# A change to a kernel

A Trainium2 kernel in Tile for eight cores. Each change is traced through the code before it is run; then its result is given, and at the end why.

## The inputs

From the reference program:

~~~python
D_MODEL = 1024
BATCH = 1
SEQ = 1024
DEPTH = 2
N_META = 16
CHUNK = 64
N_PAD = (-N_META) % CHUNK
DN_HEADS = 4
DN_HEAD_DIM = 128
DN_WIDTH = DN_HEADS * DN_HEAD_DIM
SC_GROUPS = 4
SC_WIDTH = D_MODEL - DN_WIDTH
MIX_WIDTH = DN_WIDTH + SC_WIDTH
DN_CONV = 3
SC_CONV = 3
D_FF = ((-(-8 * D_MODEL // 3) + 255) // 256) * 256
RMS_EPS = 1e-6
L2_EPS = 1e-6
IN_SIZES = (3 * DN_WIDTH, DN_WIDTH, 2 * DN_HEADS, 2 * DN_HEADS, SC_WIDTH, SC_WIDTH, SC_WIDTH)
IN_WIDTH = 4 * DN_WIDTH + 4 * DN_HEADS + 3 * SC_WIDTH
kernel_name = "hymba_gdn_shortconv_encoder"
_drawn_inputs = setup_float32
def setup_float32(seed: int = 0) -> dict:
    key = jax.random.key(0)
    ks = jax.random.split(key, 16)
    f32 = jnp.float32
    x = jax.random.normal(ks[0], (BATCH, SEQ, D_MODEL), f32)
    meta_tokens = jax.random.normal(ks[1], (N_META, D_MODEL), f32)
    norm1_w = 1.0 + 0.01 * jax.random.normal(ks[2], (DEPTH, D_MODEL), f32)
    w_in = jax.random.normal(ks[3], (DEPTH, D_MODEL, IN_WIDTH), f32) * D_MODEL ** -0.5
    conv_qkv_w = jax.random.normal(ks[4], (DEPTH, DN_CONV, 3 * DN_WIDTH), f32) * DN_CONV ** -0.5
    a_log = jnp.log(jax.random.uniform(ks[5], (DEPTH, 2, DN_HEADS), f32, minval=1.0, maxval=16.0))
    dt = jnp.exp(jax.random.uniform(ks[6], (DEPTH, 2, DN_HEADS), f32,
                                    minval=math.log(1e-3), maxval=math.log(1e-1)))
    dt_bias = dt + jnp.log(-jnp.expm1(-dt))
    dn_norm_w = 1.0 + 0.01 * jax.random.normal(ks[7], (DEPTH, DN_HEAD_DIM), f32)
    sc_conv_w = jax.random.normal(ks[8], (DEPTH, SC_CONV, SC_WIDTH), f32) * SC_CONV ** -0.5
    w_out = jax.random.normal(ks[9], (DEPTH, MIX_WIDTH, D_MODEL), f32) * MIX_WIDTH ** -0.5
    norm2_w = 1.0 + 0.01 * jax.random.normal(ks[10], (DEPTH, D_MODEL), f32)
    w_gate_up = jax.random.normal(ks[11], (DEPTH, D_MODEL, 2 * D_FF), f32) * D_MODEL ** -0.5
    w_down = jax.random.normal(ks[12], (DEPTH, D_FF, D_MODEL), f32) * D_FF ** -0.5
    final_norm_w = 1.0 + 0.01 * jax.random.normal(ks[13], (D_MODEL,), f32)
    return {"x": x, "meta_tokens": meta_tokens, "norm1_w": norm1_w, "w_in": w_in,
            "conv_qkv_w": conv_qkv_w, "a_log": a_log, "dt_bias": dt_bias,
            "dn_norm_w": dn_norm_w, "sc_conv_w": sc_conv_w, "w_out": w_out,
            "norm2_w": norm2_w, "w_gate_up": w_gate_up, "w_down": w_down,
            "final_norm_w": final_norm_w}
def setup_float32(seed=0):
    import zlib
    import numpy as np
    out = dict(_drawn_inputs(seed))
    spreads = {}
    factors = {'meta_tokens': 2.865,
     'norm1_w': 3.116,
     'dn_norm_w': 8.0,
     'norm2_w': 6.153,
     'final_norm_w': 5.486}
    for name, (base, spread) in spreads.items():
        noise = np.random.default_rng([zlib.crc32(name.encode()), seed]).standard_normal(out[name].shape)
        drawn = base * np.exp(spread * noise) if base else spread * noise
        out[name] = __import__('jax').numpy.asarray(drawn.astype(out[name].dtype))
    for name, factor in factors.items():
        out[name] = (out[name] * factor).astype(out[name].dtype)
    return out
def setup_inputs():
    return {k: jnp.asarray(v).astype(jnp.bfloat16) for k, v in setup_float32(0).items()}
~~~

## The kernel

This version passes the check below. Parts that the changes do not touch are left out, as marked.

~~~python
import contextlib
import ml_dtypes
import numpy as np
import concourse.bass as bass
from concourse import mybir
from concourse.kernels.custom_comms.operand import DstId, remote_transfer
from concourse.libnrt import PhysicalAddress, get_dma_mask_from_physical, logical_to_physical_core_id
ACT = mybir.ActivationFunctionType
ALU = mybir.AluOpType
BF = mybir.dt.bfloat16
F32 = mybir.dt.float32
ALLC = ("core_a", "core_b", "hbm")
GROUPS = [list(range(8))]
NT = 130
NO = 132
NB = 10
DQ = 4
DFF = 2816
EPS = 1e-6
def input_shard_spec():
    return {"x": (None, ALLC, None), "meta_tokens": (ALLC, None)}
def _tables():
    P, F = np.meshgrid(np.arange(128), np.arange(128), indexing="ij")
# ... lines 24 to 41 left out
def kernel(tc, ins, outs):
    nc = tc.nc
    with contextlib.ExitStack() as es:
        _body(tc, nc, nc.vector, nc.scalar, nc.gpsimd, nc.tensor, ins, outs, es)
def _body(tc, nc, V, S, G, T, ins, outs, es):
# ... lines 47 to 55 left out
    def ps(shape, dt=F32):
        return pp.tile(shape, dt, name="ps", tag="ps")
    def pfl(shape, dt=F32):
        return pf.tile(shape, dt, name="pf", tag="pf")
    def ct(shape, dt, name, tag=None):
        return cp.tile(shape, dt, name=name, tag=tag or name)
    def order(later, earlier):
        tc.add_manual_dep(later.ins, earlier.ins.name,
                          mybir.DependencyInfo(mybir.DependencyClass.NoSync, mybir.DependencyReason.DATA),
                          reason="engine order")
    def chain(seq):
        for a, b in zip(seq, seq[1:]):
            order(b, a)
# ... lines 69 to 81 left out
    def load_wba(eng, l):
        eng.dma_start(out=wba[l][:], in_=ins["w_in"][l][:, 2048:2064].rearrange("(k p) c -> p k c", p=128))
# ... lines 84 to 108 left out
    def wdma(out, in_):
        i = nc.sync.dma_start(out=out, in_=in_)
        if gates:
            tc.add_manual_dep(i.ins, gates.pop().ins.name,
                              mybir.DependencyInfo(mybir.DependencyClass.Sync, mybir.DependencyReason.DATA), reason="exchange first")
        if len(wq_dma) >= DQ:
            tc.add_manual_dep(i.ins, wq_dma[-DQ].ins.name,
                              mybir.DependencyInfo(mybir.DependencyClass.Sync, mybir.DependencyReason.DATA), reason="queue depth")
        wq_dma.append(i)
    def load_cols(src, c0, n):
        t = wp.tile([128, 4096], BF, name="w", tag="w")
        v = t[:, 0:8 * n].rearrange("p (k c) -> p k c", c=n)
        sv = src[:, c0:c0 + n].rearrange("(k p) c -> p k c", p=128)
        for q in range(4):
            wdma(v[:, q * 2:q * 2 + 2], sv[:, q * 2:q * 2 + 2])
        return v
    def load_rows(src, r0, nk):
        t = wp.tile([128, 4096], BF, name="w", tag="w")
        v = t[:, 0:nk * 1024].rearrange("p (k c) -> p k c", c=1024)
        sv = src[r0:r0 + nk * 128, :].rearrange("(k p) c -> p k c", p=128)
        for q in range(nk):
            wdma(v[:, q], sv[:, q])
        return v
# ... lines 132 to 160 left out
    G.memset(rg[:, 8], 0.0)
    G.memset(qkvc[:, :, 8], 0.0)
    G.memset(ob[:], 0.0)
    identf = ct([128, 128], F32, "identf")
    V.tensor_copy(identf[:], ident)
    identh = ct([128, 128], F32, "identh")
    V.tensor_scalar(identh[:], ident, 1.0 / 16, None, ALU.mult)
    h = ct([128, 8, NT], F32, "h")
    hw = ct([128, 8, NT], BF, "hw")
    xn = ct([128, 8, NT], BF, "xn")
    sq = ct([128, 8, NT], BF, "sq")
    pn = ct([128, 16], F32, "pn")
    pc = ct([128, 68], F32, "pc")
    n1w = [pn[:, l * 8:l * 8 + 8] for l in range(2)]
    n2w = [pc[:, l * 8:8 + l * 8] for l in range(2)]
    fnw = pc[:, 16:24]
    dnw = [pc[:, 24 + l:25 + l] for l in range(2)]
    scw = [pc[:, 26 + l * 12:38 + l * 12] for l in range(2)]
    cw = [pc[:, 50 + l * 9:59 + l * 9] for l in range(2)]
    def prep(m0, n, w, N, eng=V):
        S.activation(sq[:, m0:m0 + n, 0:N], h[:, m0:m0 + n, 0:N], ACT.Square)
        i = eng.tensor_tensor(hw[:, m0:m0 + n, 0:N], h[:, m0:m0 + n, 0:N], w[:, m0:m0 + n].unsqueeze(2).broadcast_to([128, n, N]), ALU.mult)
        return i
    eA = ct([128, 2], F32, "eA")
    i_eA = S.activation(eA[:], adt[:], ACT.Exp)
    dtb = ct([128, 2, 8], F32, "dtb")
    V.tensor_scalar(dtb[:].rearrange("p l j -> p (l j)"), dtt[:], 16.0, None, ALU.mult)
    negA = ct([128, 2, 9], F32, "negA")
    for l in range(2):
        V.tensor_scalar(negA[:, l], valid, eA[:, l:l + 1], -1.0, ALU.mult, ALU.mult)
    p = ps([128, 16])
    T.matmul(p[:], lhsT=nrow[:], rhs=ident[0:16, 0:16], start=True, stop=True)
    V.tensor_copy(pn[:], p[:])
    p = ps([128, 8, 2])
    for k in range(8):
        T.matmul(p[:, k], lhsT=mt[:, k * 128:(k + 1) * 128], rhs=ident[0:2, 0:2], start=True, stop=True)
    V.tensor_copy(h[:, :, 128:130], p[:])
    def warm(n, after=None):
        p = pfl([128, 4, 128])
        for _ in range(n):
            i = T.matmul(p[:], lhsT=zeros[:], rhs=zeros[:].unsqueeze(1).broadcast_to([128, 4, 128]), start=True, stop=True)
            if after is not None:
                order(i, after)
    warm(4)
    for k4 in range(2):
        p = ps([128, 4, 128])
        for k in range(4):
            T.matmul(p[:, k], lhsT=xt[:, (k4 * 4 + k) * 128:(k4 * 4 + k + 1) * 128], rhs=ident, start=True, stop=True)
        V.tensor_copy(h[:, k4 * 4:k4 * 4 + 4, 0:128], p[:])
        i_hw = prep(k4 * 4, 4, n1w[0], NT)
    def seed(x, shape, name):
        yi = sp.tile(shape, mybir.dt.int32, name=name + "i", tag=name + "i")
        V.tensor_scalar(yi[:], x.bitcast(mybir.dt.int32), -0.5, float(0x5F3759DF), ALU.mult, ALU.add)
        return yi[:].bitcast(F32)
    def rsqrt_step(x, shape, name, out=None):
        y = seed(x, shape, name)
        t = sp.tile(shape, F32, name=name + "t", tag=name + "t")
        V.tensor_tensor(t[:], y, y, ALU.mult)
        w = sp.tile(shape, F32, name=name + "w", tag=name + "w")
        V.tensor_tensor(w[:], t[:], x, ALU.mult)
        ys = sp.tile(shape, F32, name=name + "s", tag=name + "s")
        V.tensor_scalar(ys[:], y, -5.0 / 16, None, ALU.mult)
        q = sp.tile(shape, F32, name=name + "q", tag=name + "q")
        V.scalar_tensor_tensor(q[:], w[:], -21.0 / 5, w[:], ALU.add, ALU.mult)
        q2 = sp.tile(shape, F32, name=name + "r", tag=name + "r")
        V.scalar_tensor_tensor(q2[:], q[:], 7.0, w[:], ALU.add, ALU.mult)
        if out is None:
            out = sp.tile(shape, F32, name=name + "y", tag=name + "y")[:]
        V.scalar_tensor_tensor(out, q2[:], -7.0, ys[:], ALU.add, ALU.mult)
        return out
    def rsqrt_cols(cols, name):
        ys = [seed(x, [x.shape[0], 1], f"{name}{j}") for j, x in enumerate(cols)]
        for c in (3.0, 12.0):
            ts = []
            for j, x in enumerate(cols):
                t = sp.tile([x.shape[0], 1], F32, name=f"{name}t{j}", tag=f"{name}t{j}")
                V.tensor_scalar(t[:], ys[j], x, ys[j], ALU.mult, ALU.mult)
                ts.append(t)
            for j, x in enumerate(cols):
                yn = sp.tile([x.shape[0], 1], F32, name=f"{name}y{j}", tag=f"{name}y{j}")
                V.scalar_tensor_tensor(yn[:], ts[j][:], -c, ys[j], ALU.add, ALU.mult)
                ys[j] = yn[:]
        return ys
    def stats(N):
        p = ps([128, 2])
        for k in range(8):
            T.matmul(p[:, 0:1], lhsT=sq[:, k, 0:128], rhs=ones_m[:], start=(k == 0), stop=(k == 7))
        if N == NT:
            for k in range(8):
                T.matmul(p[0:2, 1:2], lhsT=sq[:, k, 128:130], rhs=ones_m[:], start=(k == 0), stop=(k == 7))
        V.tensor_scalar(nx[:, 0:1], p[:, 0:1], EPS, None, ALU.add)
        cols = [nx[:, 0:1]]
        if N == NT:
            V.tensor_scalar(nx[0:2, 1:2], p[0:2, 1:2], EPS, None, ALU.add)
            cols.append(nx[0:2, 1:2])
        return rsqrt_cols(cols, "n")
    def replicate(ys, N, after=None):
        p = ps([128, NT])
        i = T.matmul(p[:, 0:128], lhsT=ys[0].broadcast_to([128, 128]), rhs=identh[:], start=True, stop=True)
        if after is not None:
            order(i, after)
        if N == NT:
            T.matmul(p[:, 128:130], lhsT=ys[1].broadcast_to([2, 128]), rhs=identh[0:2, 0:2], start=True, stop=True)
        r = sp.tile([128, NT], F32, name="rep", tag="rep")
        V.tensor_copy(r[:, 0:N], p[:, 0:N])
        return r
    def make_xn(rep, N, eng=V):
        return eng.tensor_tensor(xn[:, :, 0:N], hw[:, :, 0:N], rep[:, 0:N].unsqueeze(1).broadcast_to([128, 8, N]), ALU.mult)
    last_silu = None
    i_exp = []
    pool_last = []
    def silu(out, in_):
        nonlocal last_silu
        i = S.activation(out, in_, ACT.Silu)
        for e in i_exp:
            order(i, e)
        last_silu = i
        return i
    def layer(l):
        nonlocal last_silu, i_exp
        N2 = NT if l == 0 else 128
        w_in = ins["w_in"][l]
        wq = [None] * 3
        for t in (1, 0, 2):
            wq[t] = load_cols(w_in, t * 512, 512)
        wsc = [None] * 3
        for i in (1, 2):
            wsc[i] = load_cols(w_in, 2064 + i * 512, 512)
        def sm(shape, name, dt=F32, tag=None):
            return sp.tile(shape, dt, name=name, tag=tag or name, bufs=1)
        if l == 0:
            p = ps([128, 68])
            T.matmul(p[:], lhsT=prow[:], rhs=ident[0:68, 0:68], start=True, stop=True)
            V.tensor_copy(pc[:], p[:])
        dg = sm([128, 9, 128], "dg", BF)
        i_dg = G.tensor_tensor(dg[:], ident.unsqueeze(1).broadcast_to([128, 9, 128]), cw[l].unsqueeze(2).broadcast_to([128, 9, 128]), ALU.mult)
        dsp = sm([128, 1], "dsp")
        if l == 0:
            order(S.activation(dsp[:], ones_f[:, 0:1], ACT.Sqrt), i_eA)
        rbk = sm([128, 8, NT], "rbk", BF, "osum")
        rb = sm([128, 8, 2, NT], "rb", BF)
        block1 = contextlib.ExitStack()
        cc = block1.enter_context(tc.collective(replica_groups=GROUPS, shared_outs=[rg[:], rbk[:], rb[:]], sems=3))
        p = ps([128, NT])
        for k in range(8):
            T.matmul(p[:], lhsT=ones_c[:], rhs=sq[:, k, :], start=(k == 0), stop=(k == 7))
        pcol = ps([128, 2])
        for k in range(8):
            T.matmul(pcol[:, 0:1], lhsT=sq[:, k, 0:128], rhs=ones_m[:], start=(k == 0), stop=(k == 7))
        for k in range(8):
            T.matmul(pcol[0:2, 1:2], lhsT=sq[:, k, 128:130], rhs=ones_m[:], start=(k == 0), stop=(k == 7))
        rep = sp.tile([128, NT], F32, name="rep", tag="rep")
        i_sr = S.activation(rep[:], p[:], ACT.Sqrt, scale=1.0 / 1024, bias=epsc[:])
        i_rp = V.reciprocal(rep[:], rep[:])
        sc = sm([128, 2], "sc")
        y = []
        for j, r in ((0, 128), (1, 2)):
            i_sp = S.activation(sc[0:r, j:j + 1], pcol[0:r, j:j + 1], ACT.Sqrt, scale=1.0 / 256, bias=eps16[0:r])
            order(i_sp, i_sr)
            order(V.reciprocal(sc[0:r, j:j + 1], sc[0:r, j:j + 1]), i_rp)
            y.append(sc[0:r, j:j + 1])
        order(S.activation(dsp[:], ones_f[:, 0:1], ACT.Softplus), i_sp)
        p = ps([128, 2, 16])
        for k in range(8):
            T.matmul(p[:, 0], lhsT=hw[:, k, 0:128], rhs=wba[l][:, k], start=(k == 0), stop=(k == 7))
        for k in range(8):
            T.matmul(p[0:2, 1], lhsT=hw[:, k, 128:130], rhs=wba[l][:, k], start=(k == 0), stop=(k == 7))
        gsx = sp.tile([128, 8, 2], F32, name="gsx", tag="gsx")
        gsm = sp.tile([2, 8, 2], F32, name="gsm", tag="gsm")
        ga = sp.tile([128, 2, 8], F32, name="ga", tag="ga")
        V.scalar_tensor_tensor(ga[:, 0], p[:, 0, 8:16], y[0], dtb[:, l], ALU.mult, ALU.add)
        V.scalar_tensor_tensor(ga[0:2, 1], p[0:2, 1, 8:16], y[1], dtb[0:2, l], ALU.mult, ALU.add)
        S.activation(gsx[:, :, 1], ga[:, 0], ACT.Softplus, scale=1.0 / 16)
        i_sm = S.activation(gsm[:, :, 1], ga[0:2, 1], ACT.Softplus, scale=1.0 / 16)
        V.tensor_scalar(gsx[:, :, 0], p[:, 0, 0:8], y[0], None, ALU.mult)
        V.tensor_scalar(gsm[:, :, 0], p[0:2, 1, 0:8], y[1], None, ALU.mult)
        order(S.activation(dsp[:], ones_f[:, 0:1], ACT.Exp), i_sm)
        inc = cc.remote_dma_broadcast_einops(rgx, gsx[:], remote_sem=cc.sems[0], rearrange="R p S f -> S p R f")
        inc += cc.remote_dma_broadcast_einops(rg[0:16, 8], gsm[:], remote_sem=cc.sems[0], rearrange="R p S f -> S (R p) f")
        cc.wait_inc(cc.sems[0], inc, acquire=[rg[:]])
        xk = sm([128, 8, NT], "xk", BF)
        xqv = sm([128, 8, 2, NT], "xs", BF)
        pk = [ps([128, 2, NT]) for _ in range(2)]
        for h0 in (0, 2):
            for i in range(2):
                for k in range(8):
                    i_kp = T.matmul(pk[h0 // 2][:, i], lhsT=wq[1][:, k, (h0 + i) * 128:(h0 + i + 1) * 128], rhs=hw[:, k, :], start=(k == 0), stop=(k == 7))
        for h0 in (0, 2):
            V.tensor_tensor(xk[:, h0:h0 + 2], pk[h0 // 2][:], rep[:].unsqueeze(1).broadcast_to([128, 2, NT]), ALU.mult)
            i_xk = V.tensor_copy(xk[:, 4 + h0:6 + h0], xk[:, h0:h0 + 2])
        inc = cc.remote_dma_broadcast_einops(rbk[:], xk[:], remote_sem=cc.sems[1], rearrange="R p S f -> S p R f")
        cc.wait_inc(cc.sems[1], inc, acquire=[rbk[:]])
        def qv(hd, pool=ps):
            p = pool([128, 2, NT])
            mms = []
            for i, t in enumerate((0, 2)):
                for k in range(8):
                    mms.append(T.matmul(p[:, i], lhsT=wq[t][:, k, hd * 128:(hd + 1) * 128], rhs=hw[:, k, :], start=(k == 0), stop=(k == 7)))
            e = V.tensor_tensor(xqv[:, hd], p[:], rep[:].unsqueeze(1).broadcast_to([128, 2, NT]), ALU.mult)
            order(e, i_xk)
            S.activation(xqv[:, hd + 4], xqv[:, hd], ACT.Copy)
            return mms, e
        def qv_send():
            inc = cc.remote_dma_broadcast_einops(
                rb[:].rearrange("p r t f -> p r (t f)"), xqv[:].rearrange("p r t f -> p r (t f)"),
                remote_sem=cc.sems[2], rearrange="R p S f -> S p R f")
            cc.wait_inc(cc.sems[2], inc, acquire=[rb[:]])
            block1.close()
        pe, dv, ac = [], [], []
        qm, qe = [], []
        order(make_xn(rep, NT, G), cc.triggers[-1])
        for hd in range(2):
            mms, e = qv(hd)
            qm.append(mms)
            qe.append(e)
            pe += mms[0], mms[-1]
        eb = sm([128, 9], "eb")
        i_eb = S.activation(eb[:], rg[:, :, 0], ACT.Exp, scale=-1.0 / 16)
        g = sm([128, 9], "g")
        i_g = V.tensor_tensor(g[:], rg[:, :, 1], negA[:, l], ALU.mult)
        beta = sm([128, 9], "beta")
        V.tensor_scalar(eb[:], eb[:], 1.0, None, ALU.add)
        i_beta = V.reciprocal(beta[:], eb[:])
        pg = ps([128, 2, 9])
        pe.append(T.matmul(pg[:, 0], lhsT=tri, rhs=g[:], start=True, stop=True))
        pe.append(T.matmul(pg[:, 1], lhsT=ones_f[:], rhs=g[:], start=True, stop=True))
        Gc = sm([128, 2, 9], "Gc")
        dv += qe[0], qe[1], i_g, V.tensor_copy(Gc[:], pg[:]), i_beta
        eG = sm([128, 2, 9], "eG")
        ac += i_eb, S.activation(eG[:], Gc[:], ACT.Exp)
        gl = eG[:, 1]
        ekd = sm([128, 9], "ekd")
        i_ekd = V.tensor_tensor(ekd[:], Gc[:, 1], Gc[:, 0], ALU.subtract)
        i_ekx = S.activation(ekd[:], ekd[:], ACT.Exp)
        D = sm([128, 9, 128], "D", BF)
        eGr = sm([128, 9, 128], "eGr", BF)
        Dm = sm([128, 9, 128], "Dm", BF)
        Du = sm([128, 9, 128], "Du", BF)
        XA = sm([128, 9, 128], "XA", BF)
        XQ = sm([128, 9, 128], "XQ", BF)
        V.tensor_copy(mbk[:, 1:17].rearrange("p (r two) -> p r two", two=2), rbk[:, :, 128:130])
        i_mbk = V.tensor_copy(mbk[:, 17:18], rbk[:, 0, 0:1])
        gates.append(i_mbk)
        dec = []
        for c0, n in ((0, 4), (4, 4), (8, 1)):
            p = ps([128, n, 128])
            mms = [T.matmul(p[:, i], lhsT=g[:, c0 + i:c0 + i + 1].broadcast_to([128, 128]), rhs=tri, start=True, stop=True) for i in range(n)]
            if c0 > 0:
                i_eGr = S.activation(eGr[:, c0:c0 + n], p[:], ACT.Exp)
            df = sp.tile([128, 4, 128], F32, name="df", tag="df")
            i_df = V.tensor_tensor(df[:, 0:n], p[:], Gc[:, 0, c0:c0 + n].unsqueeze(2).broadcast_to([128, n, 128]), ALU.subtract)
            if c0 == 0:
                i_ab = V.scalar_tensor_tensor(df[:, 0:n], df[:, 0:n], -1.0, df[:, 0:n], ALU.mult, ALU.min)
            else:
                i_ab = S.activation(df[:, 0:n], df[:, 0:n], ACT.Abs)
            i_D = S.activation(D[:, c0:c0 + n], df[:, 0:n], ACT.Exp, scale=1.0 if c0 == 0 else -1.0)
            if c0 == 0:
                i_eGr = S.activation(eGr[:, c0:c0 + n], p[:], ACT.Exp)
            i_Du = V.tensor_tensor(Du[:, c0:c0 + n], D[:, c0:c0 + n], up.unsqueeze(1).broadcast_to([128, n, 128]), ALU.mult)
            dec.append(dict(pe=[mms[0], mms[-1]], sub=i_df, ab=i_ab, D=i_D, eGr=i_eGr, Du=i_Du))
        i_exp = [i_eb, i_ekx] + [d[k] for d in dec for k in ("D", "eGr")]
        box = {"proj": []}
        edge = sp.tile([128, 16], BF, name="edge", tag="edge")
        eall = sp.tile([128, 8, 16], BF, name="eall", tag="eall")
        pcs = sm([128, 4, 134], "pcs", BF)
        cs = sm([128, 4, NT], "cs", BF)
        bs = sm([128, 4, NT], "bs", BF)
        zs = sm([128, 4, NT], "zs", BF)
        mix = sm([128, 8, NT], "mix", BF, "xk")
        MG = ((0, 3), (3, 3), (6, 2))
        def proj1(p, i, w, o):
            for k in range(8):
                mm = T.matmul(p[:, i], lhsT=w[:, k, o * 128:(o + 1) * 128], rhs=xn[:, k, :], start=(k == 0), stop=(k == 7))
                box["proj"].append(mm)
                if k == 0:
                    order(mm, box["mm"])
        oall = sm([128, 8, NO], "oall", BF)
        block2 = contextlib.ExitStack()
        def f_c(i0, i):
            if i == 0:
                box["pc"] = pfl([128, 2, NT])
            proj1(box["pc"], i, wsc[1], i0 + i)
            if i == 1:
                S.activation(cs[:, i0:i0 + 2], box["pc"][:], ACT.Copy)
        def f_h(i0, i):
            if i == 0:
                box["ph"] = pfl([128, 2, NT])
            p = box["ph"]
            proj1(p, i, wsc[2], i0 + i)
            if i == 1:
                V.tensor_tensor(pcs[:, i0:i0 + 2, 5:133], cs[:, i0:i0 + 2, 0:128], p[:, :, 0:128], ALU.mult)
                V.tensor_tensor(pcs[:, i0:i0 + 2, 1:3], cs[:, i0:i0 + 2, 128:130], p[:, :, 128:130], ALU.mult)
                if i0 == 2:
                    send_edge()
        def send_edge():
            ev = edge[:].rearrange("p (t e) -> p t e", e=4)
            V.tensor_copy(ev[:, :, 0:2], pcs[:, :, 1:9].rearrange("p t (a b) -> p t a b", b=4)[:, :, :, 0])
            V.tensor_copy(ev[:, :, 2:3], pcs[:, :, 2:3])
            V.tensor_copy(ev[:, :, 3:4], pcs[:, :, 132:133])
            cc2 = block2.enter_context(tc.collective(replica_groups=GROUPS, shared_outs=[eall[:], oall[:]], sems=2))
            inc = cc2.remote_dma_broadcast_einops(eall[:], edge[:], remote_sem=cc2.sems[0], repeat="R p f -> S p R f")
            cc2.wait_inc(cc2.sems[0], inc, acquire=[eall[:]])
            box["cc2"] = cc2
        def halo():
            er = eall[:].rearrange("p r (t k a) -> p k t a r", t=4, k=2)
            G.tensor_copy(first[:, :, 0:16].rearrange("p t (a r) -> p t a r", a=2), er[:, 0])
            G.tensor_copy(last[:, :, 1:17].rearrange("p t (a r) -> p t a r", a=2), er[:, 1])
            lv_ = last[:, :, 0:16].rearrange("p t (a r) -> p t a r", a=2)
            rv_ = first[:, :, 1:17].rearrange("p t (a r) -> p t a r", a=2)
            G.tensor_copy(pcs[:, :, 0:8].rearrange("p t (a b) -> p t a b", b=4)[:, :, :, 0:1], lv_[:, :, :, bass.ds(pid, 1)])
            for a, col in ((0, 3), (1, 133)):
                G.tensor_copy(pcs[:, :, col:col + 1], rv_[:, :, a, bass.ds(pid, 1)])
        fill = []
        def f_b(i0, i):
            if i == 0:
                box["p"] = pfl([128, 2, NT])
            proj1(box["p"], i, wsc[0], i0 + i)
            if i == 1:
                S.activation(bs[:, i0:i0 + 2], box["p"][:], ACT.Copy)
        def z_mm(j):
            hd, k = divmod(j, 8)
            if j % 16 == 0:
                box["z"] = ps([128, 2, NT])
            pq.append(T.matmul(box["z"][:, hd % 2], lhsT=wz[:, k, hd * 128:(hd + 1) * 128], rhs=xn[:, k, :], start=(k == 0), stop=(k == 7)))
            if j % 16 == 15:
                silu(zs[:, hd - 1:hd + 1], box["z"][:])
                if hd == 3:
                    V.tensor_scalar(zs[:], zs[:], dnw[l], None, ALU.mult)
        i_mix = []
        def f_sc(i0):
            p = pfl([128, 2, 132])
            for i in range(2):
                for kk in range(3):
                    T.matmul(p[:, i], lhsT=dgs[:, kk * 4 + i0 + i], rhs=pcs[:, i0 + i, kk:kk + 132], start=(kk == 0), stop=(kk == 2))
            i_mix.append(V.tensor_tensor(mix[:, 4 + i0:6 + i0, 0:128], p[:, :, 4:132], bs[:, i0:i0 + 2, 0:128], ALU.mult))
            V.tensor_tensor(mix[:, 4 + i0:6 + i0, 128:130], p[:, :, 0:2], bs[:, i0:i0 + 2, 128:130], ALU.mult)
        for i0 in (0, 2):
            for f in (f_c, f_h):
                for i in range(2):
                    fill.append(lambda f=f, i0=i0, i=i: f(i0, i))
        for i0 in (0, 2):
            for i in range(2):
                fill.append(lambda i0=i0, i=i: f_b(i0, i))
        def filler(cnt=1):
            n0 = len(box["proj"])
            for _ in range(cnt):
                if fill:
                    fill.pop(0)()
            return box["proj"][n0:]
        def recv_qv():
            for t in range(2):
                V.tensor_copy(mb[:, t, 1:17].rearrange("p (r two) -> p r two", two=2), rb[:, :, t, 128:130])
            V.tensor_copy(mb[:, :, 17:18], rb[:, 0, :, 0:1])
        def silu2(out, p, n):
            th = sp.tile([128, 4, 128], F32, name="th", tag="th")
            tv = th[:].rearrange("p a b -> p (a b)")[:, 0:n]
            i_th = S.activation(tv, p, ACT.Tanh, scale=0.5)
            i_exp.append(i_th)
            return i_th, V.scalar_tensor_tensor(out, tv, 1.0, p, ALU.add, ALU.mult)
        def conv_meta_k():
            p = pfl([128, 16])
            mms = [T.matmul(p[:], lhsT=dg[:, kk * 3 + 1], rhs=mbk[:, kk:kk + 16], start=(kk == 1), stop=(kk == 2)) for kk in (1, 0, 2)]
            return mms, silu2(qkvc[:, 1, 8, 0:16], p[:], 16)
        def conv_meta_qv():
            p = ps([128, 2, 16])
            for i, t in enumerate((0, 2)):
                for kk in (1, 0, 2):
                    T.matmul(p[:, i], lhsT=dg[:, kk * 3 + t], rhs=mb[:, i, kk:kk + 16], start=(kk == 1), stop=(kk == 2))
            for i, t in enumerate((0, 2)):
                silu(qkvc[:, t, 8, 0:16], p[:, i])
        def conv(c0, t):
            src = rbk[:] if t == 1 else rb[:, :, t // 2]
            p = pfl([128, 4, 128])
            mm = T.matmul(p[:], lhsT=dg[:, 3 + t], rhs=src[:, c0:c0 + 4, 0:128], start=True, stop=False)
            if t != 1:
                order(mm, box["mm"])
            T.matmul(p[:, :, 1:128], lhsT=dg[:, t], rhs=src[:, c0:c0 + 4, 0:127], start=False, stop=False)
            if c0 == 0:
                T.matmul(p[:, 0, 0:1], lhsT=dg[:, t], rhs=src[:, 7, 129:130], start=False, stop=False)
                T.matmul(p[:, 1:4, 0:1], lhsT=dg[:, t], rhs=src[:, 0:3, 127:128], start=False, stop=False)
            else:
                T.matmul(p[:, :, 0:1], lhsT=dg[:, t], rhs=src[:, c0 - 1:c0 + 3, 127:128], start=False, stop=False)
            n = 4 if c0 == 0 else 3
            T.matmul(p[:, 0:n, 127:128], lhsT=dg[:, 6 + t], rhs=src[:, c0 + 1:c0 + 1 + n, 0:1], start=False, stop=False)
            m2 = T.matmul(p[:, :, 0:127], lhsT=dg[:, 6 + t], rhs=src[:, c0:c0 + 4, 1:128], start=False, stop=True)
            if t == 1:
                return [mm, m2], silu2(qkvc[:, 1, c0:c0 + 4].rearrange("p a b -> p (a b)"), p[:].rearrange("p a b -> p (a b)"), 512)
            else:
                silu(qkvc[:, t, c0:c0 + 4], p[:])
        dgs = sm([128, 12, 128], "dgs", BF)
        i_dgs = G.tensor_tensor(dgs[:], ident.unsqueeze(1).broadcast_to([128, 12, 128]), scw[l].unsqueeze(2).broadcast_to([128, 12, 128]), ALU.mult)
        if pool_last:
            order(i_dgs, pool_last[0])
            order(i_dg, pool_last[0])
        sqk = sm([128, 2, 9, 128], "sqk", BF)
        ssx = sm([128, 2, 9], "ssx")
        br = sm([128, 9], "br")
        inV = sm([128, 9], "inV")
        inK = sm([128, 9], "inK")
        cU = sm([128, 9], "cU")
        osc = sm([128, 9, 2], "osc")
        t9 = sm([128, 9], "t9")
        def ssk(c0, n):
            r = slice(c0, c0 + n)
            i_sk = V.tensor_tensor(sqk[:, 1, r], qkvc[:, 1, r], qkvc[:, 1, r], ALU.mult)
            p = ps([128, n])
            mms = [T.matmul(p[:, i:i + 1], lhsT=sqk[:, 1, c0 + i], rhs=ones_c[:, 0:1], start=True, stop=True) for i in range(n)]
            vs = [V.tensor_scalar(ssx[:, 1, r], p[:], 4.0 * EPS, None, ALU.add),
                  V.reciprocal(cU[:, r], ssx[:, 1, r]),
                  V.tensor_tensor(cU[:, r], cU[:, r], beta[:, r], ALU.mult)]
            return mms, i_sk, vs
        def kscal1():
            V.tensor_scalar(inK[:], cU[:], isB, isF, ALU.mult, ALU.add)
            V.tensor_tensor(inK[:], inK[:], eG[:, 0], ALU.mult)
            V.tensor_scalar(osc[:, :, 0], cU[:], isF, isB, ALU.mult, ALU.add)
            V.tensor_scalar(osc[:, :, 1], osc[:, :, 0], -1.0, None, ALU.mult)
        def kscal2():
            rk = rsqrt_step(ssx[:, 1], [128, 9], "k9")
            V.tensor_tensor(br[:], beta[:], rk, ALU.mult)
            V.tensor_tensor(t9[:], ssx[:, 1], rk, ALU.mult)
            V.tensor_scalar(t9[:], t9[:], isF, None, ALU.mult)
            V.scalar_tensor_tensor(inV[:], br[:], isB, t9[:], ALU.mult, ALU.add)
        U = sm([128, 9, 128], "U", BF)
        DA = sm([128, 2, 9, 128], "DA", BF)
        VK = sm([128, 2, 9, 128], "VK", BF)
        def gram_k(c0, n):
            p = ps([128, n, 128])
            mms = [T.matmul(p[:, i], lhsT=qkvc[:, 1, c0 + i], rhs=qkvc[:, 1, c0 + i], start=True, stop=True) for i in range(n)]
            box["mm"] = mms[-1]
            vs = [V.scalar_tensor_tensor(U[:, c0 + i], p[:, i], cU[:, c0 + i:c0 + i + 1], Du[:, c0 + i], ALU.mult, ALU.mult) for i in range(n)]
            return mms, vs
        ktok = sm([128, 9, 128], "ktok", BF, "D")
        def bc(x, c0, n):
            return x[:, c0:c0 + n].unsqueeze(2).broadcast_to([128, n, 128])
        def tok(t, dst, c0, n):
            p = pfl([128, n, 128])
            for i in range(n):
                T.matmul(p[:, i], lhsT=qkvc[:, t, c0 + i], rhs=ident, start=True, stop=True)
            S.activation(dst[:, c0:c0 + n], p[:], ACT.Copy)
        def tok_k(c0, n):
            tok(1, ktok, c0, n)
            r = slice(c0, c0 + n)
            order(G.tensor_tensor(DA[:, 0, r], ktok[:, r], bc(ekd, c0, n), ALU.mult), box["cc2"].triggers[0])
            G.tensor_tensor(VK[:, 1, r], ktok[:, r], bc(inK, c0, n), ALU.mult)
        def tok_v(c0, n):
            p = pfl([128, n, 128])
            for i in range(n):
                T.matmul(p[:, i], lhsT=qkvc[:, 2, c0 + i], rhs=ident, start=True, stop=True)
            if c0 == 0:
                V.tensor_tensor(VK[:, 0, 0:4], p[:], bc(inV, 0, 4), ALU.mult)
            else:
                for i in range(n):
                    S.activation(VK[:, 0, c0 + i], p[:, i], ACT.Copy, scale=inV[:, c0 + i:c0 + i + 1])
        def q_side(c0, n):
            r = slice(c0, c0 + n)
            V.tensor_tensor(XQ[:, r], qkvc[:, 0, r], eGr[:, r], ALU.mult)
            V.tensor_tensor(sqk[:, 0, r], qkvc[:, 0, r], qkvc[:, 0, r], ALU.mult)
        def ssq():
            p = pfl([128, 2, 8])
            for c in range(8):
                T.matmul(p[:, 0, c:c + 1], lhsT=sqk[:, 0, c], rhs=ones_c[:, 0:1], start=True, stop=True)
            if l == 0:
                for r in range(8):
                    T.matmul(p[0:2, 1, r:r + 1], lhsT=sqk[:, 0, 8, 2 * r:2 * r + 2], rhs=ones_c[:, 0:1], start=True, stop=True)
            V.tensor_scalar(ob[:, :, 130], p[:, 0], EPS, 128.0 * EPS, ALU.add, ALU.mult)
            if l == 0:
                V.tensor_scalar(ob[0:2, :, 131], p[0:2, 1], EPS, 128.0 * EPS, ALU.add, ALU.mult)
        def gram_q(c0, n):
            p = pfl([128, n, 128])
            for i in range(n):
                T.matmul(p[:, i], lhsT=qkvc[:, 1, c0 + i], rhs=qkvc[:, 0, c0 + i], start=True, stop=True)
            V.tensor_tensor(DA[:, 1, c0:c0 + n], p[:], Dm[:, c0:c0 + n], ALU.mult)
        TC = sm([128, 2, 9, 128], "TC", BF)
        def inv_init(c0, n):
            if l == 0:
                for a in (0, 2):
                    G.tensor_copy(p1[:, a:a + 2].rearrange("p a b f -> p (a b) f"), ident.unsqueeze(1).broadcast_to([128, 18, 128]))
            i_tc = G.tensor_copy(TC[:].rearrange("p t n f -> p (t n) f"), ident.unsqueeze(1).broadcast_to([128, 2 * n, 128]))
            box["tc"] = i_tc
            if pool_last:
                order(i_tc, pool_last[0])
        def blk(ap, b, odd):
            return ap.rearrange("p (n two b) -> p n two b", two=2, b=b)[:, :, odd]
        def blkn(ap, b, odd):
            return ap.rearrange("p n (m two b) -> p n m two b", two=2, b=b)[:, :, :, odd]
        def inv_a(c0, n, lv):
            b = 1 << lv
            p = ps([128, n, 64])
            pv = p[:].rearrange("p n (m b) -> p n m b", b=b)
            m0 = T.matmul(pv, lhsT=ident, rhs=blk(ident, b, 0).unsqueeze(1).broadcast_to([128, n, 64 // b, b]), start=True, stop=False)
            for i in range(n):
                box["mm"] = T.matmul(p[:, i], lhsT=U[:, c0 + i], rhs=blk(TC[:, 1, c0 + i], b, 0), start=False, stop=(i == n - 1))
            i_p = V.tensor_tensor(blkn(p1[:, lv, c0:c0 + n], b, 0), pv,
                            lev[:, lv].rearrange("p (m b) -> p m b", b=b).unsqueeze(1).broadcast_to([128, n, 64 // b, b]), ALU.mult)
            return [m0, box["mm"]], i_p
        def inv_b(c0, n, lv, dve):
            b = 1 << lv
            cs_ = slice(c0, c0 + n)
            P = p1[:, lv]
# ... lines 660 to 663 left out
            for i in range(n):
                box["mm"] = T.matmul(pb[:, i], lhsT=P[:, c0 + i], rhs=blk(TC[:, 0, c0 + i], b, 1), start=True, stop=True)
            S.activation(blkn(TC[:, 1, cs_], b, 0), pa[:].rearrange("p n (m b) -> p n m b", b=b), ACT.Copy)
            pbv = pb[:].rearrange("p n (m b) -> p n m b", b=b)
            if dve:
                V.tensor_copy(blkn(TC[:, 0, cs_], b, 1), pbv)
            else:
                S.activation(blkn(TC[:, 0, cs_], b, 1), pbv, ACT.Copy)
        inv_init(0, 9)
        cA, (thA, stA) = conv(0, 1)
# ... lines 674 to 676 left out
        gA, UA = gram_k(0, 4)
        for hd in (2, 3):
            mms, e = qv(hd)
            qm.append(mms)
            qe.append(e)
        qv_send()
        aA, pA = inv_a(0, 4, 0)
# ... lines 684 to 688 left out
        dA, dB, dM = dec
        for mms in (dA["pe"], cA, dB["pe"], cB, dM["pe"], cM, ssA, gA, qm[2], qm[3], aA, ch, ssB, gB, gM):
            pe += mms[0], mms[-1]
        chain(pe)
        dv += [dA["sub"], dA["ab"], i_mbk, stA, sqA, dA["Du"], dB["sub"], cuA[0], cuA[1], dM["sub"], cuA[2], *UA, pA, qe[2], stB, stM, sqB, qe[3], *cuB, dB["Du"], dM["Du"], *UB, *UM]
        chain(dv)
        order(i_ekd, UA[-1])
        ac += [thA, dA["D"], dA["eGr"], dB["eGr"], thB, dM["eGr"], thM, dB["ab"], dB["D"], dM["ab"], dM["D"], i_ekx]
# ... lines 697 to 710 left out
        def conv_q2():
            conv(4, 0)
            conv_meta_qv()
# ... lines 714 to 733 left out
        UW = sm([128, 2, 9, 128], "UW", BF, "rb")
        Bm = sm([128, 9, 128], "Bm", F32, "sqk")
        def fin1(c0, n, dve):
            p = ps([128, n, 2, 128])
            for i in range(n):
                T.matmul(p[:, i], lhsT=TC[:, bass.ds(isb_r, 1), c0 + i].rearrange("p o f -> p (o f)"), rhs=VK[:, :, c0 + i], start=True, stop=True)
            if dve:
                dvf.append(V.tensor_tensor(UW[:, :, c0:c0 + n].rearrange("p t n f -> p n t f"), p[:], osc[:, c0:c0 + n].unsqueeze(3).broadcast_to([128, n, 2, 128]), ALU.mult))
            else:
                for i in range(n):
                    for j in (1, 0):
                        S.activation(UW[:, j, c0 + i], p[:, i, j], ACT.Copy, scale=osc[:, c0 + i, j:j + 1])
        f2 = []
        pq = []
        dvf = []
        def fin2(c0, n):
            pa = ps([128, n, 128])
            pb = ps([128, n, 128])
            for i in range(n):
                T.matmul(pa[:, i], lhsT=UW[:, 1, c0 + i], rhs=DA[:, 0, c0 + i], start=True, stop=True)
            for i in range(n):
                f2.append(T.matmul(pb[:, i], lhsT=DA[:, 0, c0 + i], rhs=UW[:, 0, c0 + i], start=True, stop=True))
            dvf.append(V.tensor_tensor(XA[:, c0:c0 + n], XA[:, c0:c0 + n], pa[:], ALU.add))
            S.activation(Bm[:, c0:c0 + n], pb[:], ACT.Copy)
        def fin3(c0, n):
            p = pfl([128, n, 128])
            for i in range(n):
                pq.append(T.matmul(p[:, i], lhsT=ident, rhs=XQ[:, c0 + i], start=True, stop=False))
                pq.append(T.matmul(p[:, i], lhsT=UW[:, 1, c0 + i], rhs=DA[:, 1, c0 + i], start=False, stop=True))
            S.activation(XQ[:, c0:c0 + n], p[:], ACT.Copy)
        fin1(8, 1, False)
        fin1(0, 2, True)
# ... lines 766 to 773 left out
        def dyn(ap, idx):
            return ap[:, bass.ds(idx, 1)]
# ... lines 776 to 778 left out
        def o_u(n):
            ph = n + isb_r * (7 - 2 * n)
            po = pfl([128, 128])
            pq.append(T.matmul(po[:], lhsT=dyn(UW[:, 0], ph).rearrange("p o f -> p (o f)"), rhs=dyn(DA[:, 1], ph).rearrange("p o f -> p (o f)"), start=True, stop=False))
            return po
        def o_out(n):
            ph = n + isb_r * (7 - 2 * n)
            po = o_u(n)
            pq.append(T.matmul(po[:], lhsT=Sa[:, n], rhs=dyn(XQ[:], ph).rearrange("p o f -> p (o f)"), start=False, stop=True))
            box["ob"] = S.activation(dyn(ob, ph)[:, :, 0:128], po[:].unsqueeze(1), ACT.Copy)
        def out_half(p, m0, ks):
            for i in range(2):
                for k in ks:
                    mm = T.matmul(p[:, i, 0:N2], lhsT=wo[k // 4][:, k % 4, (m0 + i) * 128:(m0 + i + 1) * 128], rhs=mix[:, k, 0:N2], start=(k == 4 and i == 0), stop=(k == 3 and i == 1))
                    if ks[0] == 4:
                        order(mm, pq[-1])
                        pq.append(mm)
# ... lines 796 to 846 left out
        for i0 in (0, 2):
            for hd in (i0, i0 + 1):
                i_ss = T.matmul(p[:, hd:hd + 1], lhsT=osq[:, hd, 0:128], rhs=ones_v[:], start=True, stop=True)
                if l == 0:
                    T.matmul(p[0:2, 4 + hd:5 + hd], lhsT=osq[:, hd, 128:130], rhs=ones_v[:], start=True, stop=True)
        V.tensor_tensor(ox[:, 0:4], p[:, 0:4], oall[:, 0:4, 130], ALU.add)
        if l == 0:
# ... lines 854 to 864 left out
        for i0 in (0, 2):
            p = pfl([128, 2, NT])
            for i in range(2):
                hd = i0 + i
                T.matmul(p[:, i, 0:128], lhsT=yob[:, hd:hd + 1].broadcast_to([128, 128]), rhs=ident, start=True, stop=True)
                if l == 0:
                    T.matmul(p[:, i, 128:130], lhsT=yob[0:2, 4 + hd:5 + hd].broadcast_to([2, 128]), rhs=ident[0:2, 0:2], start=True, stop=True)
            V.tensor_tensor(mix[:, i0:i0 + 2, 0:N2], osum[:, i0:i0 + 2, 0:N2], p[:, :, 0:N2], ALU.mult)
        pool_last.clear()
# ... lines 874 to 883 left out
        act = sp.tile([128, 22, NT], BF, name="act", tag="xs", bufs=1)
        blk_g = blk_u = None
        for i0 in range(0, 22, 2):
# ... lines 887 to 902 left out
            sg = sp.tile([128, 2, NT], BF, name="sg", tag="sg")
            if i0 == 0:
                rep = replicate(y, N2)
            if i0 < 4:
                rb2 = rep[:, 0:N2].unsqueeze(1).broadcast_to([128, 2, N2])
                gt = sp.tile([128, 2, NT], F32, name="gt", tag="gt")
                V.tensor_tensor(gt[:, :, 0:N2], pg_[:, :, 0:N2], rb2, ALU.mult)
                silu(sg[:, :, 0:N2], gt[:, :, 0:N2])
                ut = sp.tile([128, 2, NT], F32, name="ut", tag="ut")
# ... lines 912 to 937 left out
    for k4 in range(2):
# ... lines 939 to 943 left out
        else:
            V.reciprocal(ys[:], std[:])
            S.activation(ot[:, 0:512], p[:].rearrange("p k f -> p (k f)"), ACT.Copy, scale=ys[:])
    with tc.collective(replica_groups=GROUPS, shared_outs=[og[:]], sems=7) as cc:
        for arm in tc.SwitchCoreId([mybir.EngineType.Pool], n=512):
            rank = arm.logical % 8
            def phys(lg):
                return logical_to_physical_core_id(lg, arm.node_id_4, trn_type="TRN2")
# ... lines 952 to 966 left out
~~~

## The check

Each version is built for the chip and then run in the instruction-level simulator with its race detector on. The run must end, and the outputs must be finite and agree with the reference within bounds. A version can fail by a data race, a semaphore race, a deadlock, NaN or inf, wrong values, a read of memory that it has not written, or a refusal by the build. The simulator fills memory that was never written with NaN and refuses most reads of bytes that still belong to an earlier tile. Tile gives a tile its slot at its first write; tiles of one tag take their slots in the order in which the code first writes them, while other ready work may be reordered; a deadlock over slots is found when the kernel is built.

## Change 1, to the kernel above

~~~diff
--- before.py
+++ after.py
@@ -358,7 +358,7 @@
                     mms.append(T.matmul(p[:, i], lhsT=wq[t][:, k, hd * 128:(hd + 1) * 128], rhs=hw[:, k, :], start=(k == 0), stop=(k == 7)))
             e = V.tensor_tensor(xqv[:, hd], p[:], rep[:].unsqueeze(1).broadcast_to([128, 2, NT]), ALU.mult)
             order(e, i_xk)
-            S.activation(xqv[:, hd + 4], xqv[:, hd], ACT.Copy)
+            qa.append(S.activation(xqv[:, hd + 4], xqv[:, hd], ACT.Copy))
             return mms, e
         def qv_send():
             inc = cc.remote_dma_broadcast_einops(
@@ -367,7 +367,7 @@
             cc.wait_inc(cc.sems[2], inc, acquire=[rb[:]])
             block1.close()
         pe, dv, ac = [], [], []
-        qm, qe = [], []
+        qm, qe, qa = [], [], []
         order(make_xn(rep, NT, G), cc.triggers[-1])
         for hd in range(2):
             mms, e = qv(hd)
@@ -378,6 +378,8 @@
         i_eb = S.activation(eb[:], rg[:, :, 0], ACT.Exp, scale=-1.0 / 16)
         g = sm([128, 9], "g")
         i_g = V.tensor_tensor(g[:], rg[:, :, 1], negA[:, l], ALU.mult)
+        order(qe[1], i_g)
+        order(qa[1], i_eb)
         beta = sm([128, 9], "beta")
         V.tensor_scalar(eb[:], eb[:], 1.0, None, ALU.add)
         i_beta = V.reciprocal(beta[:], eb[:])
~~~

### Trace

1. The diff, hunk by hunk.
 - Hunk 1, in `qv`: the ScalarE copy `S.activation(xqv[:, hd + 4], xqv[:, hd], ACT.Copy)` is kept and its handle appended to `qa`. Operands, shapes and indices are unchanged.
 - Hunk 2: `qm, qe = [], []` becomes `qm, qe, qa = [], [], []`.
 - Hunk 3: after `i_g`, two edges are added: `order(qe[1], i_g)` on VectorE and `order(qa[1], i_eb)` on ScalarE. No tile, tag, PSUM bank or semaphore index changes.

2. Is `qa` bound when `qv` first runs? `qv` is a closure defined above the binding, but its first call is in `for hd in range(2)`, after `qm, qe, qa = [], [], []`. After the trips hd=0 and hd=1, `qe` holds the two multiplies for xqv[:,0] and xqv[:,1], and `qa` holds the copies into xqv[:,4] and xqv[:,5]. Index 1 therefore exists in both lists when hunk 3 uses it. The later trips hd=2 and hd=3 only append. Each call of `layer` rebinds the lists. This closes.

3. What direction does `order` give? It is `def order(later, earlier)` with `tc.add_manual_dep(later.ins, earlier.ins.name, ...NoSync...)`. So `order(qe[1], i_g)` makes `qe[1]` follow `i_g`, and `order(qa[1], i_eb)` makes `qa[1]` follow `i_eb`. In both cases the instruction made to follow was traced earlier than the one it now waits on. That alone is no fault: the same chain in the kernel orders `i_mbk` after `dA["ab"]`, though `i_mbk` is created before the `dec` loop.

4. The ScalarE edge: does `i_eb` need anything that `qa[1]` produces? `i_eb = S.activation(eb[:], rg[:, :, 0], ACT.Exp, ...)` reads `rg`, which arrives with `cc.wait_inc(cc.sems[0], inc, acquire=[rg[:]])`, and writes `eb`. `qa[1]` reads xqv[:,1] and writes xqv[:,5]. The sends on `cc.sems[0]` carry `gsx` and `gsm`, computed from `ga` and the gate matmul, not from `xqv`. `ac += i_eb, S.activation(eG[:], Gc[:], ACT.Exp)` does not name `qa[1]`. Taken alone, no path back from `qa[1]` to `i_eb` appears in the printed lines.

5. The VectorE edge: does `i_g` need `qe[1]`? By data, no: `i_g` reads `rg[:, :, 1]` and `negA[:, l]` and writes `g`, while `qe[1]` reads a PSUM tile and `rep` and writes xqv[:,1]. The order lists must be followed as well.

6. The list `dv` starts as `[]`. A few lines below the new edges stands the unchanged line `dv += qe[0], qe[1], i_g, V.tensor_copy(Gc[:], pg[:]), i_beta`. Later `dv += [dA["sub"], dA["ab"], i_mbk, ...]` only appends, and then `chain(dv)` runs.

7. Running `chain(dv)` by hand, `for a, b in zip(seq, seq[1:]): order(b, a)`:
 - pair 1: (qe[0], qe[1]) gives `order(qe[1], qe[0])`;
 - pair 2: (qe[1], i_g) gives `order(i_g, qe[1])`;
 - pair 3: (i_g, Gc copy) gives `order(copy, i_g)`.
 Pair 2 says that `i_g` follows `qe[1]`; hunk 3 says that `qe[1]` follows `i_g`. The two edges form a cycle of length two between two VectorE instructions.

8. Could something remove one of the edges? `add_manual_dep` only adds, and no printed line reassigns `dv` or `qe` between the two places. The left-out lines 674 to 676 and 684 to 688 lie between them; the verdict rests on the printed ones. The diff does not touch the `dv +=` line, so its order was not swapped to match. NoSync changes the kind of wait, not the direction of the edge: the scheduler still must place each instruction before the other.

9. Consequences: neither `qe[1]` nor `i_g` can become ready. `g` is never written, so the `pg` matmuls, `Gc` and everything behind them cannot be placed, and `qv_send` lacks xqv[:,1]. This happens in layer 0 and depends on no timing.

10. Races and values: the added edges only constrain order, no access moved, and no new bytes are read. No other fault is met first.

11. Weighing: the ScalarE edge closes alone, while the VectorE edge contradicts pair 2 of `chain(dv)` on every schedule. The forecast is a dependency cycle that stops the build's scheduling, a deadlock.

Verdict before the run: it deadlocks (chance of passing: 3 in 100).

### Result

The version deadlocked.

~~~text
concourse.bass_interp.DeadlockException: Deadlock detected!
Core 0, ins I-407, InstTensorTensor from kernel.py::359 deadlocked waiting for instruction I-412, InstTensorTensor from kernel.py::380 to start in instruction I-407
Core 0, ins I-408, InstActivation from kernel.py::361 deadlocked waiting for instruction I-407, InstTensorTensor from kernel.py::359 to complete in instruction I-408
Core 0, ins I-412, InstTensorTensor from kernel.py::380 deadlocked waiting for instruction I-407, InstTensorTensor from kernel.py::359 to start in instruction I-412
Core 0, ins I-415, InstReciprocal from kernel.py::385 deadlocked waiting for instruction I-420, InstTensorCopy from kernel.py::390 to start in instruction I-415
Core 0, ins I-417, InstMatmult from kernel.py::387 deadlocked waiting for instruction I-412, InstTensorTensor from kernel.py::380 to complete in instruction I-417
Core 0, ins I-418, InstMatmult from kernel.py::388 deadlocked waiting for instruction I-412, InstTensorTensor from kernel.py::380 to complete in instruction I-418
Core 0, ins I-418, InstMatmult from kernel.py::388 deadlocked waiting for instruction I-417, InstMatmult from kernel.py::387 to start in instruction I-418
Core 0, ins I-420, InstTensorCopy from kernel.py::390 deadlocked waiting for instruction I-418, InstMatmult from kernel.py::388 to complete in instruction I-420
Core 0, ins I-420, InstTensorCopy from kernel.py::390 deadlocked waiting for instruction I-417, InstMatmult from kernel.py::387 to complete in instruction I-420
Core 0, ins I-420, InstTensorCopy from kernel.py::390 deadlocked waiting for instruction I
~~~

## Trying a fix

Step 7 found it: I-407 (line 359, `qe[1]`) and I-412 (line 380, `i_g`) wait for each other to start. `order(qe[1], i_g)` set it off. The repair must supply one order, so `dv` takes `i_g` first, which keeps both new edges.

~~~diff
--- before.py
+++ after.py
@@ -388,5 +388,5 @@
         pe.append(T.matmul(pg[:, 1], lhsT=ones_f[:], rhs=g[:], start=True, stop=True))
         Gc = sm([128, 2, 9], "Gc")
-        dv += qe[0], qe[1], i_g, V.tensor_copy(Gc[:], pg[:]), i_beta
+        dv += qe[0], i_g, qe[1], V.tensor_copy(Gc[:], pg[:]), i_beta
         eG = sm([128, 2, 9], "eG")
         ac += i_eb, S.activation(eG[:], Gc[:], ACT.Exp)
~~~

The chain becomes `qe[0]`, `i_g`, `qe[1]`, the `Gc` copy, `i_beta`, so its second pair repeats the new edge. `i_g` needs `rg`, whose sends do not use `xqv`, and holds no PSUM slot. The risk is that `qe[1]` and its PSUM tile now wait for the gate exchange, with a further cycle possible in left-out order lists. No printed path leads back, so passing is likely. Chance of passing: 90 in 100.

The patched version passed the check.

The pass confirms that agreement between the chain and the added edge removes the deadlock, and that no further cycle hid behind it; the patched version was not run on a chip. The patch cures the fault for the check and keeps the whole change. It gives up the freedom of `qe[1]` to run before the gate exchange arrives. The swapped line alone would give the same VectorE order, so `order(qe[1], i_g)` is now redundant.

## Why change 1 failed

The rule comes from the code: `order` makes its first argument follow its second, `chain` does so for each neighbouring pair of its list, and `add_manual_dep` adds an edge without replacing an earlier one. All edges, together with the data dependencies and also where they lead through other engines, must therefore leave no cycle. In the passing kernel only the chain ordered this pair, so the same `dv` line was harmless.

On a chip. The build stops while the instructions are being ordered, so no program exists and nothing reaches a chip.

The trace in hindsight. The forecast was right, and by the real cause; step 7 decided it. Steps 2, 3 and 6, on which it rests, hold. The consequence that step 9 draws for the `pg` matmuls is borne out by the message.

Step 8 mentions left-out lines, but its conclusion rests on the printed `dv +=` and `chain(dv)`. Step 4 closed the ScalarE edge only by the printed lines; the patched version keeps `order(qa[1], i_eb)` and passes, which settles that doubt for the check.

To carry over. When a change adds a pairwise `order` edge, look up both instructions in every list later given to `chain`, and confirm that their sequence there runs the same way as the new edge. Where they do not stand in one list, confirm that no path of other edges and data dependencies leads back from the instruction made to follow to the one that it waits for.
